# A change to a kernel

A Trainium2 kernel in raw Bass. Each change is traced through the code before it is run; then its result is given, and at the end why.

## The inputs

From the reference program:

~~~python
D_MODEL = 1024
BATCH = 1
SEQ = 256
DEPTH = 2
N_MIXERS = 2
N_RGLRU_LAYERS = (DEPTH + 1) // 2
N_DSA_LAYERS = DEPTH // 2
RMS_EPS = 1e-6
ROPE_THETA = 500000.0
LRU_W = D_MODEL
LRU_BLOCKS = 16
LRU_BW = LRU_W // LRU_BLOCKS
LRU_CONV = 4
LRU_C = 8.0
ATT_HEADS = 8
ATT_HD = 128
ATT_W = ATT_HEADS * ATT_HD
ATT_ROT = ATT_HD // 4
IDX_HEADS = 8
IDX_HD = 64
IDX_ROT = IDX_HD // 4
TOPK_MAX = 256
DSA_Q_BLOCK = 32
MEM_TOKENS = 256
MEM_HEADS = 4
MEM_HD = 128
MEM_W = MEM_HEADS * MEM_HD
D_FF = 2816
FFN_CONV = 3
LRU_IN_SIZES = (LRU_W, LRU_W, MEM_W)
DSA_IN_SIZES = (ATT_W, ATT_W, ATT_W, IDX_HEADS * IDX_HD, IDX_HD, IDX_HEADS, MEM_W)
LRU_IN = sum(LRU_IN_SIZES)
DSA_IN = sum(DSA_IN_SIZES)
kernel_name = "hybrid_rglru_dsa_memxattn_convffn"
~~~

The reference program's inputs, by name, type and shape:

~~~text
x: float32 [1, 256, 1024]
mem: float32 [1, 256, 1024]
positions: int32 [1, 256]
norm_mix: float32 [2, 1024]
norm_ffn: float32 [2, 1024]
mem_norm: float32 [1024]
final_norm: float32 [1024]
w_mem_kv: float32 [2, 1024, 1024]
w_ffn_up: float32 [2, 1024, 5632]
ffn_conv_w: float32 [2, 3, 5632]
ffn_conv_b: float32 [2, 5632]
w_ffn_down: float32 [2, 2816, 1024]
lru_w_in: float32 [1, 1024, 2560]
lru_conv_w: float32 [1, 4, 1024]
lru_conv_b: float32 [1, 1024]
lru_w_a: float32 [1, 16, 64, 64]
lru_b_a: float32 [1, 1024]
lru_w_x: float32 [1, 16, 64, 64]
lru_b_x: float32 [1, 1024]
lru_lambda: float32 [1, 1024]
lru_w_out: float32 [1, 1536, 1024]
dsa_w_in: float32 [1, 1024, 4168]
dsa_w_out: float32 [1, 1536, 1024]
~~~

## The kernel

This version passes the check below. Parts that the changes do not touch are left out, as marked.

~~~python
import math
from contextlib import ExitStack
import numpy as np
import concourse.bass as bass
from concourse import mybir
P = 128
S = 256
D = 1024
NT = S // P
KD = D // P
MEM_H, MEM_HD = 4, 128
MEM_W = MEM_H * MEM_HD
LRU_TAPS = 4
FF = 2816
FFN_TAPS = 3
# ... lines 16 to 21 left out
FC = 2 * FF // P
# ... lines 23 to 38 left out
        self.before = chans if kind == "chan" else toks
        self.after = self.before + 2
# ... lines 41 to 49 left out
        for turn, (kind, name) in enumerate(groups):
# ... lines 51 to 58 left out
GROUPS, START, U_END = place_groups()
U_OUT = (START["out0"], START["out1"])
U_FFN = (START["ffn0"], START["ffn1"])
RING = 3
C_MIX, C_FFN, C_MEM, C_LCW, C_LCB, C_BA, C_BX, C_LAM = 0, 16, 32, 40, 72, 80, 88, 96
C_MISC = 104
C_F = (C_FFN_W0, C_FFN_W1) = (C_MISC, C_MISC + (FFN_TAPS + 1) * FC)
NPRM = C_MISC + 2 * (FFN_TAPS + 1) * FC
def trunk(nc, x_in, mem_in, pos_in, norm_mix, norm_ffn, mem_norm, final_norm, w_mem_kv, w_ffn_up, ffn_conv_w,
          ffn_conv_b, w_ffn_down, lru_w_in, lru_conv_w, lru_conv_b, lru_w_a, lru_b_a, lru_w_x, lru_b_x,
          lru_lambda, lru_w_out, dsa_w_in, dsa_w_out, out):
# ... lines 70 to 72 left out
    with ExitStack() as ctx:
        def sb(name, shape, dt=fp32):
            return ctx.enter_context(nc.sbuf_tensor(name, shape, dt))
        def sem(name):
            return ctx.enter_context(nc.semaphore(name))
        w_raw = sb("w_raw", [P, RING, 2048])
        w_hi = sb("w_hi", [P, RING, 2048], f32r)
        w_lo = sb("w_lo", [P, RING, 2048], f32r)
        x = sb("x_res", [P, NT, D])
        hT = sb("hT", [P, KD, 2, S], f32r)
# ... lines 83 to 88 left out
        prm = sb("prm", [P, NPRM])
# ... lines 90 to 101 left out
        arena = sb("arena", [P, 12 * 1024])
        xn = scratch[:, :].rearrange("p (t d) -> p t d", t=NT)
        prob = scratch[:, 0:1024].rearrange("p (b n) -> p b n", b=2)
        probT = scratch[:, 1024:1536]
        chan_low = scratch[:, 1536:2048].rearrange("p (e s) -> p e s", e=2)
        def part(kib, n, pattern=None, **dims):
            v = arena[:, kib * 256:kib * 256 + n]
            return v.rearrange(pattern, **dims) if pattern else v
        B = [part(8 * n, 2048, "p (c s) -> p c s", c=KD) for n in range(6)]
# ... lines 111 to 117 stand in the diff
        turns = part(26, NT * 24, "p (t f) -> p t f", t=NT)
        wrap = part(27, NT * 24, "p (t f) -> p t f", t=NT)
        pos_i = part(28, NT).bitcast(i32)
        pos_f = part(29, NT)
        lam_t = part(30, 6 * KD, "p (r c) -> p r c", r=6)
        ffn_low = part(0, 1024, "p (c s) -> p c s", c=4)
        ffn_u = part(4, 1024, "p (c s) -> p c s", c=4)
        ffn_y = part(8, 1024, "p (c s) -> p c s", c=4)
        ffn_g = part(12, 512, "p (c s) -> p c s", c=2)
        ffn_p = part(14, 512, "p (c s) -> p c s", c=2)
        fill_low = part(20, 512, "p (e s) -> p e s", e=2)
        qk_tok = part(0, 4096, "p (t h d) -> p t h d", t=NT, h=2 * AH)
        v_tok = part(16, 2048, "p (t d) -> p t d", t=NT)
        qkT = part(24, 4096, "p (h s) -> p h s", h=2 * AH)
        ikT = part(28, 512, "p (e s) -> p e s", e=2)
        ikpad = part(30, 512, "p (t e d) -> p t e d", t=NT, e=2)
        iqT = part(32, 1024, "p (c s) -> p c s", c=4)
        iq_tok = part(36, 1024, "p (t h d) -> p t h d", t=NT, h=IH)
        score = part(40, 384)
        kbias = arena[:, 40 * 256 + 384:40 * 256 + 768]
        ikw_tok = part(43, 144, "p (t d) -> p t d", t=NT)
        top8 = arena[:, 43 * 256 + 144:43 * 256 + 160].rearrange("p (t d) -> p t d", t=NT)
        rope_t = part(44, 4 * 128 * NT // 2 * 2, "p (r n) -> p r n", r=4)
        fin_g = part(20, D)
        U = [ctx.enter_context(nc.psum_tensor(f"ps_u{n}", [P, 512], fp32)) for n in range(4)]
# ... lines 143 to 150 stand in the diff
        eps_ready, zeroed, consts, inv_ready, bd_zero = sem("eps_ready"), sem("zeroed"), sem("consts"), sem("inv_ready"), sem("bd_zero")
        prm_t, prm_ready = sem("prm_transposed"), sem("prm_ready")
        chain = sem("dve_chain")
        lam_exp, lam_ready = sem("lam_exp"), sem("lam_ready")
        trig_args, trig_ready = sem("trig_args"), sem("trig_ready")
        sq_s, std_s, rstd_s, xn_ready = (sem(n) for n in ("squares", "std", "rstd", "xn_ready"))
        n_tr, n_hi, n_lo = sem("norm_transposed"), sem("norm_hi"), sem("norm_lo")
        tile_done, res_done = sem("tile_done"), sem("res_done")
        lowed, summed, copied = sem("chan_lowed"), sem("chan_summed"), sem("tok_copied")
        cv_tap, cv_acc, xc_ready = sem("conv_tap"), sem("conv_acc"), sem("xc_ready")
        gate_mm, gate_sig = sem("gate_mm"), sem("gate_sig")
        l_exp, l_tanh, l_ix, l_a2, l_gain2, l_sqrt, l_bt, l_h, l_gelu, l_y, l_yhi, l_ylo = (
            sem("lru_" + n) for n in ("exp", "tanh", "ix", "a2", "gain2", "sqrt", "bt", "h", "gelu", "y", "yhi", "ylo"))
        at_s, at_sc, at_max, at_nmax, at_exp, at_rs, at_p, at_t, at_pt, at_o, at_hi, at_lo = (
            sem("att_" + n) for n in ("s", "sc", "max", "nmax", "exp", "rsum", "p", "t", "pt", "o", "hi", "lo"))
        ik_zero, rope_i, ik_copied = sem("ik_zero"), sem("rope_i"), sem("ik_copied")
        ix_tr, ix_trc, ix_mm, ix_relu, ix_acc = (sem("idx_" + n) for n in ("tr", "trc", "mm", "relu", "acc"))
        causal_s, top_s, bias_s, bias_ready = sem("causal"), sem("top"), sem("bias"), sem("bias_ready")
        rope_q, q_tr, q_trc = sem("rope_q"), sem("q_tr"), sem("q_trc")
        f_low, f_sum, f_tap, f_acc, f_conv, f_silu, f_prod, f_hi, f_lo = (
            [sem(f"ffn{l}_{n}") for l in range(2)]
            for n in ("lowed", "summed", "tap", "acc", "conv", "silu", "prod", "hi", "lo"))
        block = ctx.enter_context(nc.Block())
        def kxc(w, k0, k, c0, c):
            return k, c, w[k0 * P:(k0 + k) * P, c0:c0 + c].rearrange("(k p) c -> p k c", p=P)
# ... lines 176 to 195 left out
        for key, groups in GROUPS.items():
# ... lines 197 to 204 left out
        def unit_size(n):
            k, c, _ = units.get(n, (2, 1024, None)) if isinstance(n, int) else (2, 1024, None)
            return k * c
        def group(key, name):
            return next(g for g in GROUPS[key] if g.name == name)
        @block.sync
        def _(sp):
            def load(n, slot, k, c, src):
                if not isinstance(n, int) or n >= RING:
                    sp.wait_ge(lo_ready, n - (RING - 1))
                sp.dma_start(w_raw[:, slot, 0:k * c].rearrange("p (k c) -> p k c", k=k), src).then_inc(raw_in[slot], 16)
            x_v = x_in[0].rearrange("(t p) d -> p t d", p=P)
            for t in range(NT):
                sp.dma_start(x[:, t, :], x_v[:, t, :]).then_inc(x_in_s[t], 16)
            for n in range(2):
# ... lines 220 to 225 stand in the diff
            for w, src in enumerate((lru_w_a, lru_w_x)):
                two = src[0].rearrange("(c e) i d -> e i c d", e=2)
                for e in range(2):
                    sp.dma_start(w_bd[64 * e:64 * e + 64, w, :, 64 * e:64 * e + 64], two[e]).then_inc(bd_in_s, 16)
            def ffn_loads(l):
                first = U_FFN[l]
                def up(n, i, half, slot):
                    load(n, slot, 8, 256, w_ffn_up[l][:, ds(half * FF + i * 256, 256)].rearrange("(k p) c -> p k c", p=P))
                def down(n, i, slot):
                    load(n, slot, 2, 1024, w_ffn_down[l][ds(i * 256, 256), :].rearrange("(k p) c -> p k c", p=P))
                up(first, 0, 0, first % RING)
                up(first + 1, 0, 1, (first + 1) % RING)
                with sp.Fori(1, NPAIR) as i:
                    up(first - 1 + i * 3, i, 0, (first - 1) % RING)
                    up(first + i * 3, i, 1, first % RING)
                    down(first + 1 + i * 3, i - 1, (first + 1) % RING)
                down(first + 3 * NPAIR - 1, NPAIR - 1, (first + 3 * NPAIR - 1) % RING)
            for n in range(3, U_FFN[0]):
                load(n, n % RING, *units[n])
            ffn_loads(0)
            for n in range(START["fill2"], U_FFN[1]):
                load(n, n % RING, *units[n])
            ffn_loads(1)
            sp.dma_start(fin_g, final_norm.rearrange("(o d) -> o d", o=1).broadcast_to((P, D))).then_inc(fg_in_s, 16)
            out_v = out[0].rearrange("(t p) d -> p t d", p=P)
            for t in range(NT):
                sp.wait_ge(out_ready, t + 1)
                sp.dma_start(out_v[:, t, :], xn[:, t, :]).then_inc(out_s, 16)
            sp.wait_ge(out_s, 16 * NT)
        @block.gpsimd
        def _(pool):
            nc.gpsimd.memset(eps_t[:, :], EPS).then_inc(eps_ready, 1)
            nc.gpsimd.memset(ident[:, :], 0.0).then_inc(zeroed, 1)
# ... lines 259 to 264 stand in the diff
                ins = nc.gpsimd.memset(inv_t[:, :, f:f + 1], float(np.float32(v)))
            ins.then_inc(inv_ready, 1)
            for h in range(2):
                cs = slice(4 * h, 4 * h + 4)
                pool.wait_ge(gate_sig, 4 * h + 4)
                nc.gpsimd.tensor_tensor(iT[:, cs, :], iT[:, cs, :], xcT[:, cs, :], ALU.mult).then_inc(l_ix, 1)
# ... lines 271 to 287 left out
        def _(act):
            def copy(dst, src):
                return nc.scalar.activation(dst, src, ACT.Copy)
            def split_hi(n, slot=None, turn=None):
                if isinstance(n, int):
                    if n >= U_END:
                        return
                    slot, turn = n % RING, 16 * (n // RING + 1)
                act.wait_ge(raw_in[slot], turn)
                if not isinstance(n, int) or n >= RING:
                    act.wait_ge(unit_done, n - (RING - 1))
                size = unit_size(n)
                copy(w_hi[:, slot, 0:size], w_raw[:, slot, 0:size]).then_inc(hi_ready, 1)
            def load_table(func):
                nc.scalar.activation(warm[:, :], eps_t[:, :], func)
            def norm_stats(k, src, scrap):
                for t in range(NT):
                    if k == 0:
                        act.wait_ge(x_in_s[t], 16)
                    elif k == 1:
                        act.wait_ge(mem_in_s, 16)
# ... lines 309 to 314 left out
            def norm_hi(k, dst, gain, banks):
                for b in range(4):
                    act.wait_ge(n_tr, 4 * k + b + 1)
                    for e in range(2):
                        c = 2 * b + e
                        ins = nc.scalar.activation(dst[:, c, 0, :], banks[b][:, e * S:(e + 1) * S], ACT.Copy,
                                                   scale=prm[:, gain + c:gain + c + 1])
                    ins.then_inc(n_hi, 1)
            def chan_lows(g, banks=None, buf=chan_low):
                act.wait_ge(unit_done, g.unit + 1)
                for e in range(2):
                    if g.before:
                        act.wait_ge(summed, g.before + e - 1)
                    src = (banks or A[2 * g.pair:2 * g.pair + 2])[e]
                    copy(buf[:, e, :], src[:, S:2 * S]).then_inc(lowed, 1)
            def tok_copies(g, dsts, banks=None):
                act.wait_ge(unit_done, g.unit + 2)
                for t in range(NT):
                    src = (banks or A[2 * g.pair:2 * g.pair + 2])[t]
                    copy(dsts[t], src[:, 0:dsts[t].free_size()]).then_inc(copied, 1)
# ... lines 335 to 344 left out
            def turned_of(m):
# ... lines 346 to 349 left out
                copy(probT[:, 0:width], TURNED[:, 0:width]).then_inc(at_pt, 1)
            def values_hi(m):
                act.wait_ge(at_o, m + 1)
                copy(cat[:, cat_tile(m), 0, :], VALUES[:, 0:S]).then_inc(at_hi, 1)
            def heads(step, lo, hi_):
                if lo <= step - 2 < hi_:
                    values_hi(step - 2)
                if lo <= step - 1 < hi_:
# ... lines 358 to 381 stand in the diff
            split_hi(2)
            norm_stats(1, mem_tok, [junk, junk])
            def conv_taps(j):
                for c in (2 * j, 2 * j + 1):
                    act.wait_ge(summed, c + 1)
                    nc.scalar.activation(xcT[:, c, :], xbT[:, c, :], ACT.Identity, bias=prm[:, C_LCB + c:C_LCB + c + 1],
                                         scale=prm[:, C_LCW + 24 + c:C_LCW + 25 + c]).then_inc(cv_tap, 1)
            g0 = {g.name: g for g in GROUPS["l0"]}
            for j in range(4):
# ... lines 391 to 396 stand in the diff
            act.wait_ge(lam_exp, 1)
            nc.scalar.activation(lam_t[:, 1, :], lam_t[:, 0, :], ACT.Exp, scale=-1.0).then_inc(lam_exp, 1)
            act.wait_ge(trig_args, 1)
            nc.scalar.activation(trig[:, 0], ang[:, :, :], ACT.Sin)
            nc.scalar.activation(trig[:, 1], wrap[:, :, :], ACT.Sin).then_inc(trig_ready, 1)
            load_table(ACT.Sigmoid)
            for name in ("mq0", "mq1"):
                chan_lows(g0[name])
                split_hi(g0[name].unit + 3)
            for c in range(KD):
                act.wait_ge(gate_mm, c + 1)
                nc.scalar.activation(rT[:, c, :], U[c % 4][:, 0:S], ACT.Sigmoid, bias=prm[:, C_BA + c:C_BA + c + 1])
                nc.scalar.activation(iT[:, c, :], U[c % 4][:, S:2 * S], ACT.Sigmoid,
                                     bias=prm[:, C_BX + c:C_BX + c + 1]).then_inc(gate_sig, 1)
# ... lines 411 to 421 left out
            split_hi(g0["mk0"].unit + 3)
            decay(0)
            chan_lows(g0["mk1"])
            split_hi(g0["mk1"].unit + 3)
            decay(1)
            load_table(ACT.Sqrt)
            split_hi(g0["mv"].unit + 3)
# ... lines 429 to 434 left out
            split_hi(g0["mv"].unit + 4)
            for j in range(4):
                g = g0[f"gate{j}"]
                chan_lows(g)
                split_hi(g.unit + 3)
# ... lines 440 to 442 left out
            act.wait_ge(summed, g0["gate3"].after)
# ... lines 444 to 446 left out
            split_hi(U_OUT[0] + 3)
            for h in range(2):
                cs = slice(4 * h, 4 * h + 4)
                act.wait_ge(l_y, h + 1)
                copy(cat[:, cs, 0, :], xbT[:, cs, :]).then_inc(l_yhi, 1)
            def out_and_norm(l, k, gain, dst=hT):
                for j in range(l + 1 - l, 5) if l == 0 else range(5):
                    split_hi(U_OUT[l] + j + 3)
                load_table(ACT.Sqrt)
                norm_stats(k, x, [xn[:, 0, :], xn[:, 1, :]])
                split_hi(U_OUT[l] + 5 + 3)
            out_and_norm(0, 2, None)
            for i, g in enumerate(GROUPS["fill1"]):
                chan_lows(g, U[2 * i:2 * i + 2], fill_low)
                if i == 0:
                    norm_hi(2, hT, C_FFN, A)
                split_hi(g.unit + 3)
            def ffn(l):
                first = U_FFN[l]
                cw, cb = C_F[l], C_F[l] + FFN_TAPS * FC
                def turn(ahead, i):
                    return ((first + ahead) // RING + 1) * 16 + i * 16
                def half(i, h, unit, ahead):
# ... lines 470 to 501 stand in the diff
            g = GROUPS["fill2"][0]
            split_hi(g.unit + 3)
            tok_copies(g, [mv[:, t, :] for t in range(NT)], U[0:2])
            norm_hi(3, hT, C_MIX + KD, A)
            split_hi(g.unit + 4)
            g1 = {g.name: g for g in GROUPS["l1"]}
# ... lines 508 to 517 left out
            def idx_relu(steps):
                for step in steps:
# ... lines 520 to 523 left out
                    nc.scalar.activation(prob[:, step % 2, 0:2 * width], U[step % 4][:, 0:2 * width], ACT.Relu,
                                         scale=ID ** -0.5).then_inc(ix_relu, 1)
            def qk_turned(c):
                for b in range(4):
                    act.wait_ge(q_tr, 4 * c + b + 1)
                    h = 4 * c + 2 * (b % 2) + AH * (b // 2)
                    copy(qkT[:, h:h + 2, :].rearrange("p h s -> p (h s)"), U[b % 2][:, :]).then_inc(q_trc, 1)
            def dense(name, mid, end):
                g = g1[name]
                if g.kind == "chan":
                    chan_lows(g)
                    split_hi(g.unit + 3)
                else:
                    act.wait_ge(unit_done, g.unit + 1)
                    split_hi(g.unit + 3)
                    mid()
                    tok_copies(g, place(name))
                    split_hi(g.unit + 4)
                end()
            def nothing():
                pass
            dense("iq", nothing, nothing)
            dense("ikw", nothing, nothing)
            dense("mq0", nothing, nothing)
            dense("mq1", nothing, nothing)
            for b in range(3):
                act.wait_ge(ix_tr, b + 1)
                dst = ikT[:, :, :] if b == 2 else iqT[:, 2 * b:2 * b + 2, :]
                copy(dst.rearrange("p c s -> p (c s)"), U[b][:, :]).then_inc(ix_trc, 1)
            dense("v0", lambda: idx_relu((0, 1)), lambda: idx_relu((2, 3)))
            dense("q0", lambda: idx_relu((4, 5)), lambda: idx_relu((6, 7)))
            dense("k0", lambda: heads(4, 4, 16), lambda: heads(5, 4, 16))
            dense("q1", lambda: heads(6, 4, 16), lambda: heads(7, 4, 16))
            dense("k1", lambda: qk_turned(0), lambda: heads(8, 4, 16))
            dense("v1", lambda: heads(9, 4, 16), lambda: (qk_turned(1), heads(10, 4, 16)))
# ... lines 559 to 565 left out
        def _(dve):
# ... lines 567 to 572 left out
            def split_lo(n, slot=None):
                if isinstance(n, int):
                    if n >= U_END:
                        return
                    slot = n % RING
                size = unit_size(n)
                dve.wait_ge(hi_ready, n + 1)
                TT(w_lo[:, slot, 0:size], w_raw[:, slot, 0:size], w_hi[:, slot, 0:size].bitcast(fp32),
                   ALU.subtract).then_inc(lo_ready, 1)
# ... lines 582 to 595 left out
            def chan_sums(g, dsts, banks=None, buf=chan_low):
                for e in range(2):
                    dve.wait_ge(lowed, g.before + e + 1)
                    src = (banks or A[2 * g.pair:2 * g.pair + 2])[e]
                    TT(dsts[e], src[:, 0:S], buf[:, e, :], ALU.add).then_inc(summed, 1)
# ... lines 601 to 635 left out
            def residual(k, last_unit, t):
# ... lines 637 to 640 left out
                for n in range(2):
                    xs = x[:, t, 512 * n:512 * n + 512]
                    TT(xs, xs, A[2 * t + n][:, :], ALU.add).then_inc(res_done, 1)
# ... lines 644 to 650 left out
            split_lo(0)
            dve.wait_ge(prm_ready, 1)
            norm_lo(0, hT, C_MIX, A)
            split_lo(1)
            split_lo(2)
            for t in range(NT):
                norm_scale(1, t, mem_tok, mem_tok)
            def conv_sums(j):
                for tap in range(1, LRU_TAPS):
                    for c in (2 * j, 2 * j + 1):
# ... lines 661 to 665 left out
                        STT(xcT[:, c, tap:], xbT[:, c, 0:S - tap], prm[:, w:w + 1], xcT[:, c, tap:], ALU.mult,
                            ALU.add).then_inc(xc_ready if tap == LRU_TAPS - 1 else cv_acc, 1)
            def softplus():
                lam = prm[:, C_LAM:C_LAM + KD]
# ... lines 670 to 684 left out
            def angles():
                dve.wait_ge(pos_in_s, 16 * NT)
# ... lines 687 to 700 left out
                link(TS(turns, wrap, math.pi, -2 * math.pi, ALU.is_gt, ALU.mult))
                link(TT(wrap, wrap, turns, ALU.add))
                link(TS(wrap, wrap, top, -top, ALU.min, ALU.max))
                TS(ang, ang, top, -top, ALU.min, ALU.max).then_inc(trig_args, 1)
            g0 = {g.name: g for g in GROUPS["l0"]}
            for j in range(4):
# ... lines 707 to 712 stand in the diff
                if j == 1:
                    norm_lo(1, memT, C_MEM, U)
            softplus()
            for j in range(2):
                g = g0[f"mq{j}"]
                chan_sums(g, [mqT[:, 2 * j + e, :] for e in range(2)])
                split_lo(g.unit + 3)
            for j in range(2):
                g = g0[f"mk{j}"]
                chan_sums(g, [mkT[:, 2 * j + e, :] for e in range(2)])
                split_lo(g.unit + 3)
# ... lines 724 to 738 left out
            split_lo(g0["mv"].unit + 3)
            gain2(1)
            recurrence(0)
            split_lo(g0["mv"].unit + 4)
            for j in range(4):
                g = g0[f"gate{j}"]
                chan_sums(g, [gbT[:, 2 * j + e, :] for e in range(2)])
                split_lo(g.unit + 3)
# ... lines 747 to 751 left out
            split_lo(U_OUT[0] + 3)
# ... lines 753 to 757 left out
            for h in range(2):
                cs = slice(4 * h, 4 * h + 4)
                dve.wait_ge(l_yhi, h + 1)
                TT(cat[:, cs, 1, :], xbT[:, cs, :], cat[:, cs, 0, :].bitcast(fp32), ALU.subtract).then_inc(l_ylo, 1)
            for j in range(1, 5):
                split_lo(U_OUT[0] + j + 3)
            residual_norm(2, U_OUT[0] + 5)
            split_lo(U_OUT[0] + 5 + 3)
            for i, g in enumerate(GROUPS["fill1"]):
                chan_sums(g, [mkT[:, 2 * i + e, :] for e in range(2)], U[2 * i:2 * i + 2], fill_low)
                if i == 0:
                    norm_lo(2, hT, C_FFN, A)
                split_lo(g.unit + 3)
            def ffn(l):
                first = U_FFN[l]
                cw = C_F[l]
                def half(i, h, ahead):
                    for c in range(2):
# ... lines 776 to 782 stand in the diff
                        dve.wait_ge(f_tap[l], i * 4 + (k + 1))
                        STT(ffn_y[:, k, 1:], ffn_u[:, k, 0:S - 1], prm[:, ds(cw + FC + ch, 1)], ffn_y[:, k, 1:], ALU.mult,
                            ALU.add).then_inc(f_acc[l], 1)
                    for c in range(2):
                        ch = i * 2 + (h * (FC // 2) + c)
                        k = 2 * h + c
                        dve.wait_ge(f_acc[l], i * 4 + (k + 1))
                        STT(ffn_y[:, k, 2:], ffn_u[:, k, 0:S - 2], prm[:, ds(cw + ch, 1)], ffn_y[:, k, 2:], ALU.mult,
                            ALU.add).then_inc(f_conv[l], 1)
                def tail(i, ahead):
                    dve.wait_ge(f_silu[l], i + 1)
                    dve.wait_ge(f_conv[l], i * 4 + 4)
                    TT(ffn_p[:, :, :], ffn_g[:, :, :], ffn_y[:, 2:4, :], ALU.mult).then_inc(f_prod[l], 1)
                    if ahead is not None:
                        split_lo(first + ahead + i * 3, (first + ahead) % RING)
                    dve.wait_ge(f_hi[l], i + 1)
                    TT(cat[:, 0:2, 1, :], ffn_p[:, :, :], cat[:, 0:2, 0, :].bitcast(fp32), ALU.subtract).then_inc(f_lo[l], 1)
                half(0, 0, 3)
                half(0, 1, 4)
                tail(0, None)
                with dve.Fori(1, NPAIR - 1) as i:
                    half(i, 0, 2)
                    half(i, 1, 3)
# ... lines 806 to 813 stand in the diff
            split_lo(START["fill2"] + 3)
            norm_lo(3, hT, C_MIX + KD, A)
            split_lo(START["fill2"] + 4)
            ropes = [0]
            def rope(v, half, f0, done, count):
                heads_ = v.shape[2]
                a, b = v[:, :, :, 0:half], v[:, :, :, half:2 * half]
                sin, cos = (trig[:, r, :, f0:f0 + half].unsqueeze(2).broadcast_to((P, NT, heads_, half)) for r in range(2))
                n = NT * heads_ * half
# ... lines 823 to 830 left out
            def rope_chunk(name, count):
                h = 4 * int(name[1]) + (AH if name[0] == "k" else 0)
                dve.wait_ge(copied, g1[name].after)
# ... lines 834 to 858 left out
            g1 = {g.name: g for g in GROUPS["l1"]}
            def splits(name, mid):
                g = g1[name]
                split_lo(g.unit + 3)
                if g.units == 2:
                    mid()
                    split_lo(g.unit + 4)
# ... lines 866 to 870 left out
            dve.wait_ge(copied, g1["ikw"].after)
# ... lines 872 to 911 left out
            dve.wait_ge(fg_in_s, 16)
            for t in range(NT):
                norm_scale(5, t, None, None)
                STT(xn[:, t, :], x[:, t, :], rstd[:, t:t + 1], fin_g, ALU.mult, ALU.mult).then_inc(out_ready, 1)
        @block.tensor
        def _(pe):
            mm = nc.tensor.matmul
            def transpose(dst, src):
                return nc.tensor.transpose(dst, src, ident[0:src.shape[0], 0:src.shape[0]])
            def weights(n):
                pe.wait_ge(lo_ready, n + 1)
            def norm_transpose(k, src, banks):
                for t in range(NT):
                    pe.wait_ge(xn_ready, 2 * k + t + 1)
                for b in range(4):
                    for e in range(2):
                        c = 2 * b + e
                        for t in range(NT):
                            ins = transpose(banks[b][:, e * S + t * P:e * S + (t + 1) * P], src[:, t, c * P:(c + 1) * P])
                    ins.then_inc(n_tr, 1)
            def channel_ready(norm, k):
                if norm is not None:
                    pe.wait_ge(n_lo, 4 * norm + k // 2 + 1)
            def chan_major(slot, e, rhs, bank, norm=None):
                for k in range(8):
                    channel_ready(norm, k)
                    at = k * 256 + e * P
                    hi_args = (bank[:, :], w_hi[:, slot, at:at + P], rhs[:, k, :, :].rearrange("p a s -> p (a s)"))
                    lo_args = (bank[:, 0:S], w_lo[:, slot, at:at + P], rhs[:, k, 0, :])
# ... lines 941 to 943 left out
                    else:
                        mm(*lo_args, start=False, stop=False)
                        last = mm(*hi_args, start=False, stop=True)
                return last
            def tok_major(slot, width, ktiles, lhs, k0, first, last, banks, done=None, norm=None):
                cols = [(n, a, min(width, a + 512)) for n, a in enumerate(range(0, width, 512))]
                for t in range(NT):
                    for k in range(ktiles):
                        if t == 0:
                            channel_ready(norm, k0 + k)
                        hi_l = lhs[:, k0 + k, 0, t * P:(t + 1) * P]
                        lo_l = lhs[:, k0 + k, 1, t * P:(t + 1) * P]
                        for part_no, (l_, src) in enumerate(((hi_l, w_hi), (hi_l, w_lo), (lo_l, w_hi))):
                            for n, a, b in cols:
                                ins = mm(banks[t][n][:, 0:b - a], l_, src[:, slot, k * width + a:k * width + b],
                                         start=(first and k == 0 and part_no == 0),
                                         stop=(last and k == ktiles - 1 and part_no == 2))
                    if done is not None and t == 0:
                        ins.then_inc(done, 1)
                return ins
            def dense_unit(g, j, lhs, banks=None, norm=None):
                n = g.unit + j
                b0, b1 = banks or A[2 * g.pair:2 * g.pair + 2]
                weights(n)
                if g.kind == "chan":
                    chan_major(n % RING, 0, lhs, b0, norm)
                    ins = chan_major(n % RING, 1, lhs, b1)
                else:
                    ins = tok_major(n % RING, unit_size(n) // 4, 4, lhs, 4 * j, j == 0, j == 1, [[b0], [b1]], None, norm)
                ins.then_inc(unit_done, 1)
            def wait_evacuated(g):
                pe.wait_ge(summed if g.kind == "chan" else copied, g.after)
            def dense(key, name, lhs, mid=None, end=None, norm=None):
                groups = GROUPS[key]
                at = [g.name for g in groups].index(name)
                if at >= 2:
                    wait_evacuated(groups[at - 2])
                for j in range(groups[at].units):
                    dense_unit(groups[at], j, lhs, None, norm)
                    for do in (mid, end)[j + 2 - groups[at].units:][:1]:
                        if do is not None:
                            do()
            def out_units(l, lhs):
                for g in GROUPS["l0" if l == 0 else "l1"][-2:]:
# ... lines 988 to 997 stand in the diff
                    tok_major(n % RING, D, 2, lhs, k0, j == 0, last, [A[0:2], A[2:4]],
                              tile_done if last else None).then_inc(unit_done, 1)
            def scores(m):
                b = m % 2
                if m >= 2:
                    if is_mem(m - 2):
# ... lines 1004 to 1016 left out
            def turn(m):
                b = m % 2
                pe.wait_ge(at_p, m + 1)
                if m:
                    pe.wait_ge(at_pt, m)
                if is_mem(m):
                    for k in range(NT):
                        for t in range(NT):
                            ins = transpose(TURNED[:, k * S + t * P:k * S + (t + 1) * P],
                                            prob[:, b, t * S + k * P:t * S + (k + 1) * P])
                else:
                    for k in range(3):
                        ins = transpose(TURNED[:, k * P:(k + 1) * P], prob[:, b, k * P:(k + 1) * P])
                ins.then_inc(at_t, 1)
# ... lines 1031 to 1043 left out
                ins.then_inc(at_o, 1)
            def heads(step, lo, hi_):
                if lo <= step < hi_:
                    scores(step)
                if lo <= step - 2 < hi_:
                    values(step - 2)
# ... lines 1050 to 1066 stand in the diff
            pe.wait_ge(bd_in_s, 64)
            pe.wait_ge(n_lo, 8)
            for c in range(KD):
                pe.wait_ge(xc_ready, c + 1)
                if c >= 4:
                    pe.wait_ge(gate_sig, c - 3)
                mm(U[c % 4][:, 0:S], w_bd[:, 0, c, :], xcT[:, c, :], start=True, stop=True)
                mm(U[c % 4][:, S:2 * S], w_bd[:, 1, c, :], xcT[:, c, :], start=True, stop=True).then_inc(gate_mm, 1)
            for name in ("mk0", "mk1", "mv"):
                dense("l0", name, memT)
            for j in range(4):
                def step(j=j):
                    if j == 0:
                        pe.wait_ge(gate_sig, KD)
                        pe.wait_ge(copied, group("l0", "mv").after)
                        pe.wait_ge(summed, group("l0", "mk1").after)
                    heads(j, 0, MEM_H)
                dense("l0", f"gate{j}", hT, end=step)
            heads(4, 0, MEM_H)
            heads(5, 0, MEM_H)
            pe.wait_ge(at_lo, MEM_H)
            out_units(0, cat)
            for i, g in enumerate(GROUPS["fill1"]):
# ... lines 1090 to 1099 stand in the diff
                    chan_major(slot, 1, hT, U[2 * h + 1]).then_inc(unit_done, 1)
                def down(i, n, slot, first_, last_):
                    weights(n)
                    pe.wait_ge(f_lo[l], i + 1)
                    tok_major(slot, D, 2, cat, 0, first_, last_, [A[0:2], A[2:4]],
                              tile_done if last_ else None).then_inc(unit_done, 1)
                up(0, 0, first, first % RING, norm)
                up(0, 1, first + 1, (first + 1) % RING)
                up(1, 0, first + 2, (first + 2) % RING)
                up(1, 1, first + 3, first % RING)
                down(0, first + 4, (first + 1) % RING, True, False)
                with pe.Fori(2, NPAIR) as i:
                    up(i, 0, first - 1 + i * 3, (first - 1) % RING)
# ... lines 1113 to 1120 stand in the diff
            dense_unit(g, 1, memT, U[0:2])
            norm_transpose(3, xn, A)
            dense("l1", "iq", hT, norm=3)
            dense("l1", "ikw", hT)
            dense("l1", "mq0", hT)
            dense("l1", "mq1", hT)
            pe.wait_ge(rope_i, 2)
            pe.wait_ge(ik_copied, 1)
            pe.wait_ge(copied, g.after)
            iq_f = iq_tok[:, :, :, :].rearrange("p t h d -> p t (h d)")
            for b in range(3):
                for e in range(2):
                    for t in range(NT):
                        src = ikpad[:, t, e, :] if b == 2 else iq_f[:, t, (2 * b + e) * P:(2 * b + e + 1) * P]
                        ins = transpose(U[b][:, e * S + t * P:e * S + (t + 1) * P], src)
                ins.then_inc(ix_tr, 1)
            def idx_scores(steps):
                pe.wait_ge(ix_trc, 3)
                for step in steps:
# ... lines 1140 to 1143 left out
                    for e in range(2):
                        ins = mm(U[step % 4][:, e * width:(e + 1) * width], iqT[:, hp, t * P:(t + 1) * P],
# ... lines 1146 to 1148 left out
            def qk_turn(c, exps):
                pe.wait_ge(rope_q, 2 * c + 2)
                pe.wait_ge(at_exp, exps)
                for b in range(4):
# ... lines 1153 to 1155 left out
                    for e in range(2):
                        for t in range(NT):
                            ins = transpose(U[b % 2][:, e * S + t * P:e * S + (t + 1) * P],
                                            qk_f[:, t, (h + e) * P:(h + e + 1) * P])
                    ins.then_inc(q_tr, 1)
            def dsa_heads(step):
                def do():
                    if step == 4:
                        pe.wait_ge(ix_relu, IH)
                        pe.wait_ge(summed, group("l1", "mq1").after)
# ... lines 1166 to 1173 left out
            dense("l1", "v0", hT, lambda: idx_scores((0, 1)), lambda: idx_scores((2, 3)))
            dense("l1", "q0", hT, lambda: idx_scores((4, 5)), lambda: idx_scores((6, 7)))
            dense("l1", "k0", hT, dsa_heads(4), dsa_heads(5))
# ... lines 1177 to 1179 left out
            pe.wait_ge(copied, group("l1", "v1").after)
# ... lines 1181 to 1203 left out
~~~

## The check

Each version is built for the chip and then run in the instruction-level simulator with its race detector on. The run must end, and the outputs must be finite and agree with the reference within bounds. A version can fail by a data race, a semaphore race, a deadlock, NaN or inf, wrong values, a read of memory that it has not written, or a refusal by the build. The simulator fills memory that was never written with NaN and refuses most reads of bytes that still belong to an earlier tile.

## Change 1, to the kernel above

~~~diff
--- before.py
+++ after.py
@@ -111,7 +111,7 @@
         xbT, xcT, rT, iT, gbT, tT = B
         w_bd = part(40, 2048, "p (w c n) -> p w c n", w=2, c=KD)
         rows = part(16, 640, "p (r c) -> p r c", r=5)
-        junk = part(16, 1024)
+        junk = part(20, 1024)
         mem_tok = part(32, 2048, "p (t d) -> p t d", t=NT)
         inv_t = part(24, NT * 24, "p (t f) -> p t f", t=NT)
         ang = part(25, NT * 24, "p (t f) -> p t f", t=NT)
@@ -143,8 +143,8 @@
         A = [ctx.enter_context(nc.psum_tensor(f"ps_a{n}", [P, 512], fp32)) for n in range(4)]
         SCORES, TURNED, VALUES = U[0:2], U[2], U[3]
         x_in_s = [sem(f"x_loaded{t}") for t in range(NT)]
-        mem_in_s, rows_in_s, pos_in_s, bd_in_s, fg_in_s = (
-            sem(n) for n in ("mem_loaded", "rows_loaded", "pos_loaded", "bd_loaded", "fg_loaded"))
+        mem_in_s, gain_in_s, rows_in_s, taps_in_s, pos_in_s, bd_in_s, fg_in_s = (
+            sem(n) for n in ("mem_loaded", "gain_loaded", "rows_loaded", "taps_loaded", "pos_loaded", "bd_loaded", "fg_loaded"))
         raw_in = [sem(f"raw_loaded{n}") for n in range(RING)]
         out_ready, out_s = sem("out_ready"), sem("out_stored")
         hi_ready, lo_ready, unit_done = sem("hi_ready"), sem("lo_ready"), sem("unit_done")
@@ -220,6 +220,13 @@
                 load(n, n, *units[n])
             sp.dma_start(mem_tok[:, :, :], mem_in[0].rearrange("(t p) d -> p t d", p=P)).then_inc(mem_in_s, 16)
             load(2, 2, *units[2])
+            for l in range(2):
+                taps = ffn_conv_w[l].rearrange("k (r c) -> (k r) c", c=P)
+                nw = FFN_TAPS * FC
+                sp.dma_start(rows[:, 1 + 2 * l, :], taps[0:P]).then_inc(taps_in_s, 16)
+                sp.dma_start(rows[0:nw - P, 2 + 2 * l, :], taps[P:nw]).then_inc(taps_in_s, 16)
+                sp.dma_start(rows[nw - P:nw - P + FC, 2 + 2 * l, :],
+                             ffn_conv_b[l].rearrange("(r c) -> r c", c=P)).then_inc(taps_in_s, 16)
             for t in range(NT):
                 sp.dma_start(pos_i[:, t:t + 1], pos_in[0, t * P:(t + 1) * P].rearrange("(p o) -> p o", o=1)).then_inc(pos_in_s, 16)
             sp.wait_ge(bd_zero, 1)
@@ -259,6 +266,10 @@
             pool.wait_ge(zeroed, 1)
             nc.gpsimd.affine_select(out=ident[:, :], in_=ident[:, :], compare_op=ALU.not_equal, fill=1.0, base=0,
                                     pattern=[[-1, P]], channel_multiplier=1).then_inc(consts, 1)
+            for v, at, n in ((norm_ffn, 16, 16), (mem_norm, 32, 8), (lru_conv_w, 40, 32), (lru_conv_b, 72, 8),
+                             (lru_b_a, 80, 8), (lru_b_x, 88, 8), (lru_lambda, 96, 8)):
+                flat = {1: "(r c) -> r c", 2: "a (r c) -> (a r) c", 3: "a b (r c) -> (a b r) c"}[len(v.shape)]
+                pool.dma_start(rows[at:at + n, 0, :], v.rearrange(flat, c=P)).then_inc(rows_in_s, 16)
             nc.gpsimd.memset(w_bd[:, :, :, :], 0.0).then_inc(bd_zero, 1)
             freqs = [THETA ** (-f / AROT) for f in range(0, AROT, 2)] + [THETA ** (-f / IROT) for f in range(0, IROT, 2)]
             for f, v in enumerate(freqs):
@@ -358,24 +369,13 @@
                     turned_of(step - 1)
                 if lo <= step < hi_:
                     exp_of(step)
-            vecs = [(norm_mix, 0, 16), (norm_ffn, 16, 16), (mem_norm, 32, 8), (lru_conv_w, 40, 32), (lru_conv_b, 72, 8),
-                    (lru_b_a, 80, 8), (lru_b_x, 88, 8), (lru_lambda, 96, 8)]
-            for v, at, n in vecs:
-                flat = {1: "(r c) -> r c", 2: "a (r c) -> (a r) c", 3: "a b (r c) -> (a b r) c"}[len(v.shape)]
-                act.dma_start(rows[at:at + n, 0, :], v.rearrange(flat, c=P)).then_inc(rows_in_s, 16)
-            for l in range(2):
-                taps = ffn_conv_w[l].rearrange("k (r c) -> (k r) c", c=P)
-                nw = FFN_TAPS * FC
-                act.dma_start(rows[:, 1 + 2 * l, :], taps[0:P]).then_inc(rows_in_s, 16)
-                act.dma_start(rows[0:nw - P, 2 + 2 * l, :], taps[P:nw]).then_inc(rows_in_s, 16)
-                act.dma_start(rows[nw - P:nw - P + FC, 2 + 2 * l, :],
-                              ffn_conv_b[l].rearrange("(r c) -> r c", c=P)).then_inc(rows_in_s, 16)
+            act.dma_start(rows[0:16, 0, :], norm_mix.rearrange("a (r c) -> (a r) c", c=P)).then_inc(gain_in_s, 16)
             act.wait_ge(eps_ready, 1)
             load_table(ACT.Sqrt)
             norm_stats(0, x, [xn[:, 0, :], xn[:, 1, :]])
             split_hi(0)
             act.wait_ge(prm_t, 1)
-            copy(prm[:, :], U[0][:, 0:NPRM]).then_inc(prm_ready, 1)
+            copy(prm[:, 0:16], U[0][:, 0:16]).then_inc(prm_ready, 1)
             act.wait_ge(prm_ready, 1)
             norm_hi(0, hT, C_MIX, A)
             split_hi(1)
@@ -391,6 +391,10 @@
                 g = g0[f"x{j}"]
                 chan_lows(g)
                 split_hi(g.unit + 3)
+                if j == 0:
+                    act.wait_ge(prm_t, 2)
+                    copy(prm[:, 16:], U[1][:, 16:NPRM]).then_inc(prm_ready, 1)
+                    act.wait_ge(prm_ready, 2)
                 conv_taps(j)
                 if j == 1:
                     norm_hi(1, memT, C_MEM, U)
@@ -470,32 +474,36 @@
                     act.wait_ge(unit_done, unit + 1)
                     for c in range(2):
                         copy(ffn_low[:, 2 * h + c, :], U[2 * h + c][:, S:2 * S]).then_inc(f_low[l], 1)
-                    split_hi(first + ahead + i * 3, (first + ahead) % RING, turn(ahead, i))
+                    if ahead is not None:
+                        split_hi(first + ahead + i * 3, (first + ahead) % RING, turn(ahead, i))
                     for c in range(2):
                         ch = i * 2 + (h * (FC // 2) + c)
                         act.wait_ge(f_sum[l], i * 4 + (2 * h + c + 1))
                         nc.scalar.activation(ffn_y[:, 2 * h + c, :], ffn_u[:, 2 * h + c, :], ACT.Identity,
                                              bias=prm[:, ds(cb + ch, 1)], scale=prm[:, ds(cw + 2 * FC + ch, 1)]).then_inc(f_tap[l], 1)
-                def tail(i, ahead):
+                def tail(i, ahead, used):
                     act.wait_ge(f_conv[l], i * 4 + 2)
                     nc.scalar.activation(ffn_g[:, :, :], ffn_y[:, 0:2, :], ACT.Silu).then_inc(f_silu[l], 1)
                     if ahead is not None:
                         split_hi(first + ahead + i * 3, (first + ahead) % RING, turn(ahead, i))
+                    if used:
                         act.wait_ge(unit_done, first + 2 + i * 3)
                     act.wait_ge(f_prod[l], i + 1)
                     copy(cat[:, 0:2, 0, :], ffn_p[:, :, :]).then_inc(f_hi[l], 1)
                 half(0, 0, first, 3)
                 half(0, 1, first + 1, 4)
-                tail(0, None)
+                tail(0, None, False)
                 with act.Fori(1, NPAIR - 1) as i:
                     half(i, 0, first - 1 + i * 3, 2)
                     half(i, 1, first + i * 3, 3)
-                    tail(i, 4)
+                    tail(i, 4, True)
                 i = NPAIR - 1
                 half(i, 0, first - 1 + 3 * i, 2)
-                half(i, 1, first + 3 * i, 3)
-                tail(i, 4)
+                half(i, 1, first + 3 * i, None)
+                tail(i, None, True)
                 load_table(ACT.Sqrt)
+                split_hi(first + 3 + 3 * i)
+                split_hi(first + 4 + 3 * i)
             ffn(0)
             norm_stats(3, x, [xn[:, 0, :], xn[:, 1, :]])
             split_hi(START["fill2"] + 2)
@@ -707,6 +715,7 @@
                 g = g0[f"x{j}"]
                 chan_sums(g, [xbT[:, 2 * j + e, :] for e in range(2)])
                 split_lo(g.unit + 3)
+                dve.wait_ge(prm_ready, 2)
                 conv_sums(j)
                 if j == 0:
                     angles()
@@ -776,7 +785,8 @@
                         dve.wait_ge(f_low[l], i * 4 + (2 * h + c + 1))
                         TT(ffn_u[:, 2 * h + c, :], U[2 * h + c][:, 0:S], ffn_low[:, 2 * h + c, :],
                            ALU.add).then_inc(f_sum[l], 1)
-                    split_lo(first + ahead + i * 3, (first + ahead) % RING)
+                    if ahead is not None:
+                        split_lo(first + ahead + i * 3, (first + ahead) % RING)
                     for c in range(2):
                         ch = i * 2 + (h * (FC // 2) + c)
                         k = 2 * h + c
@@ -806,8 +816,10 @@
                     tail(i, 4)
                 i = NPAIR - 1
                 half(i, 0, 2)
-                half(i, 1, 3)
-                tail(i, 4)
+                half(i, 1, None)
+                tail(i, None)
+                split_lo(first + 3 + 3 * i)
+                split_lo(first + 4 + 3 * i)
             ffn(0)
             residual_norm(3, U_FFN[0] + 3 * NPAIR - 1)
             split_lo(START["fill2"] + 2)
@@ -988,10 +1000,10 @@
                     wait_evacuated(g)
                 for j, k0 in enumerate(out_order):
                     n = U_OUT[l] + j
+                    if l == 0 and k0 in (0, 4):
+                        pe.wait_ge(l_ylo, k0 // 4 + 1)
                     if k0 == 0:
-                        if l == 0:
-                            pe.wait_ge(l_ylo, 2)
-                        else:
+                        if l == 1:
                             pe.wait_ge(at_lo, 16)
                     weights(n)
                     last = j == 5
@@ -1050,17 +1062,20 @@
                 if lo <= step - 1 < hi_:
                     turn(step - 1)
             pe.wait_ge(consts, 1)
-            pe.wait_ge(rows_in_s, 16 * 14)
+            norm_transpose(0, xn, A)
+            pe.wait_ge(gain_in_s, 16)
+            transpose(U[0][:, 0:16], rows[0:16, 0, :]).then_inc(prm_t, 1)
+            dense("l0", "x0", hT, norm=0)
+            pe.wait_ge(rows_in_s, 16 * 7)
+            pe.wait_ge(taps_in_s, 16 * 6)
             nw2 = (FFN_TAPS + 1) * FC - P
-            transpose(U[0][:, 0:C_MISC], rows[0:C_MISC, 0, :])
+            transpose(U[1][:, 0:C_MISC], rows[0:C_MISC, 0, :])
             for l in range(2):
-                transpose(U[0][:, C_F[l]:C_F[l] + P], rows[:, 1 + 2 * l, :])
-                last = transpose(U[0][:, C_F[l] + P:C_F[l] + P + nw2], rows[0:nw2, 2 + 2 * l, :])
+                transpose(U[1][:, C_F[l]:C_F[l] + P], rows[:, 1 + 2 * l, :])
+                last = transpose(U[1][:, C_F[l] + P:C_F[l] + P + nw2], rows[0:nw2, 2 + 2 * l, :])
             last.then_inc(prm_t, 1)
-            norm_transpose(0, xn, A)
-            dense("l0", "x0", hT, norm=0)
             dense("l0", "x1", hT)
-            pe.wait_ge(prm_ready, 1)
+            pe.wait_ge(prm_ready, 2)
             norm_transpose(1, mem_tok, U)
             for name in ("x2", "x3", "mq0", "mq1"):
                 dense("l0", name, hT)
@@ -1090,10 +1105,12 @@
                 dense_unit(g, 0, memT, U[2 * i:2 * i + 2])
                 if i == 0:
                     norm_transpose(2, xn, A)
-            def ffn(l, norm):
+            def ffn(l, norm, fillers=()):
                 first = U_FFN[l]
                 def up(i, h, n, slot, norm_=None):
                     weights(n)
+                    if fillers and isinstance(i, int) and i == 0:
+                        pe.wait_ge(summed, fillers[h].after)
                     if not (isinstance(i, int) and i == 0):
                         pe.wait_ge(f_sum[l], i * 4 - 4 + (2 * h + 2))
                     chan_major(slot, 0, hT, U[2 * h], norm_)
@@ -1113,8 +1130,7 @@
                     up(i, 1, first + i * 3, first % RING)
                     down(i - 1, first + 1 + i * 3, (first + 1) % RING, False, False)
                 down(NPAIR - 1, first + 3 * NPAIR - 1, (first + 3 * NPAIR - 1) % RING, False, True)
-            pe.wait_ge(summed, GROUPS["fill1"][-1].after)
-            ffn(0, 2)
+            ffn(0, 2, GROUPS["fill1"])
             pe.wait_ge(f_sum[0], 4 * NPAIR)
             g = GROUPS["fill2"][0]
             dense_unit(g, 0, memT, U[0:2])
~~~

### Trace

1. Hunks in order.
 - `junk` moves from KiB 16 to KiB 20 of `arena`.
 - Semaphores `gain_in_s` and `taps_in_s` are added.
 - SP takes six tap/bias DMAs into `rows[:, 1..4, :]`.
 - Pool takes seven DMAs into `rows[16:104, 0, :]`.
 - ACT keeps one DMA into `rows[0:16, 0, :]`, copies `prm[:, 0:16]` from U[0], and later copies `prm[:, 16:]` from U[1] inside j == 0.
 - ACT's ffn: the last `half`/`tail` pass `None`, `used` guards the unit wait, and two splits move behind the Sqrt table load.
 - DVE: a `prm_ready` 2 wait before `conv_sums`; the same two splits move.
 - PE: `l_ylo` is waited in two parts in `out_units`; the parameter transposes are split over U[0] and U[1]; per-pair filler waits in `up`.

2. Does the moved `junk` hit live bytes? `part(20, 1024)` is arena elements 5120 to 6143. `rows` is 4096 to 4735, `inv_t` starts at 6144, and `mem_tok` at 8192. The remaining overlap is the upper half of `rT` (KiB 16 to 23), `fill_low` and `fin_g`. `rT` is written by ACT after `gate_mm`, behind the norm 1 squares, for each of which ACT waits through `sq_s`. The move is also needed: `rows` is now read by PE after x0, while `norm_stats(1, mem_tok, [junk, junk])` may already be writing. At KiB 16 that would have collided; at KiB 20 it is disjoint.

3. Are all `rows` bytes written before they are read? Vectors: norm_mix 0–15, norm_ffn 16–31, mem_norm 32–39, conv_w 40–71, conv_b 72–79, b_a 80–87, b_x 88–95, lambda 96–103. That is 104 = C_MISC with no gap. FC = 44, so nw = 132; the second tap row takes partitions 0–3 and the bias 4–47, and nw2 = 176 − 128 = 48 matches. Seven Pool DMAs give 112 = `16 * 7`; six SP DMAs give 96 = `16 * 6`; one ACT DMA gives 16. Every wait is for the full total of its semaphore, so no partial count of one DMA can stand in for another. This meets the DMA page of the Trainium skill, which says that only the full increment means that all data landed. The big transpose reads `rows[0:C_MISC, 0, :]`, including partitions 0–15, which the earlier `gain_in_s` wait on PE covers.

4. Operand legality: the Pool DMAs are same-dtype copies of 128-element rows from DRAM to SBUF, with no PSUM operand. `flat` selects on rank with the same expressions as before, and norm_mix keeps its rank-2 form. `transpose(U[0][:, 0:16], rows[0:16, 0, :])` uses `ident[0:16, 0:16]`, behind `pe.wait_ge(consts, 1)`. NPRM = 104 + 352 = 456 columns, inside one 512-column bank.

5. Who reads `prm` early? `norm_hi(0)` and `norm_lo(0)` use columns 0–7, filled by the first copy under `prm_ready` 1. Columns 16 and up are first read by `conv_taps(0)` on ACT (C_LCW, C_LCB), after `act.wait_ge(prm_ready, 2)`, and by `conv_sums(0)` on DVE after its own wait for 2. `norm_hi(1)` with C_MEM is at j == 1, `softplus` is after the loop, and the gate biases are later. All lie behind 2.

6. PSUM: U[0] is written by PE, then read by ACT after `prm_t` 1. The second set goes to U[1], so PE does not write the bank ACT is copying. U[1] is read after `prm_t` 2, which only the last transpose raises. PE completes in order, as the TensorE page of the Trainium skill states for matmuls, and a transpose is a matmul there. `norm_transpose(1, mem_tok, U)` rewrites all four banks behind `pe.wait_ge(prm_ready, 2)`, thus after both copies.

7. Could the new start deadlock? PE: norm transposes, gain transpose, x0, then the rows waits. ACT: `prm_t` 1, copy, `norm_hi(0)`, splits 1 and 2, `norm_stats(1)`, `chan_lows(x0)` needing `unit_done` 1, and split 3 needing raw slot 0 at 32 and `unit_done` 1. Load 3 needs `lo_ready` 1 and lies behind SP's `bd_zero` wait. Pool raises `bd_zero` after merely issuing its DMAs. Then ACT waits for `prm_t` 2, which PE reaches after x0 without anything further from ACT. DVE performs `chan_sums(x0)` and split 3 before its wait for 2. The chain closes without a cycle.

8. ffn last trip. With `with act.Fori(1, NPAIR - 1)` and 2816/256 = 11 pairs, i = 10 is the last. At i = 9 the splits reach first+31 (`tail(9, 4)`), and `half(10, 0, 2)` splits first+32, the last down unit. So PE's last units need nothing that was postponed. ACT's `tail(10, None, True)` still waits `unit_done` ≥ first+32, which is down(9) = unit first+31 finished, before overwriting `cat[:, 0:2, 0, :]`. For i = 0 `used` is False, equal to the old `None` path; for i = 1 the wait is first+5, after unit first+4 = down(0). These match.

9. Postponed splits: n = first+33 and first+34 as ints, in the same order on ACT and DVE, so `hi_ready` and `lo_ready` still count units in sequence. Unit first+33 needs `unit_done` first+31 and unit first+34 needs first+32; PE supplies both without these splits. SP's load of first+34 needs `lo_ready` first+32, already met. DVE reaches its `split_lo` after `f_lo`, so down(10) is not blocked. START["fill2"]+2 then follows as first+35, provided fill2 follows the 33 ffn units, as the old ahead values 3 and 4 also imply. For l = 1 the `n >= U_END` test handles numbers past the end as before.

10. `out_units` for l = 0: k0 = 0 needs `l_ylo` 1, tiles 0–3; k0 = 4 needs 2, tiles 4–7. DVE raises one count per four tiles, in order. `out_order` is left out. The old single wait at k0 == 0 puts the other LRU tiles behind 0, but only an order with 6 before 4 would expose tile 6. No printed line shows such an order. Does a later write rely on the full wait? ACT's `ffn_low` and `cat` writes come after ffn units, which PE issues after k0 = 4; closed.

11. Filler waits. `chan_sums` for fill1 group i uses `U[2 * i:2 * i + 2]`; `up(0, h)` writes U[2h] and U[2h+1] after `summed` ≥ `fillers[h].after`. Pair h = 0 may be overwritten while group 1 is still in U[2], U[3]: disjoint banks. ACT's copies of columns S:2S precede `summed` through `lowed`, so both readers are finished. Group 1's wait still precedes any later PE read of its `mkT` values. `up(0, 0)` needs unit `first`, split in the residual phase, and `n_lo` through norm 2, both before DVE's group 1 work; no cycle.

12. `fill_low` is KiB 20–21 and the ffn buffers are KiB 0–15, so the earlier start shares no scratch between `ffn_low` and the filler group. The A banks are first rewritten in down(0), after `channel_ready` for norm 2 passed in `up(0, 0)`.

13. No fault remains. The riskiest new access is PE's late read of `rows` beside the norm 1 square scrap; it closes at `junk = part(20, 1024)`. Next is the overlapped rewrite of U[0:2], closed by `pe.wait_ge(summed, fillers[h].after)`. The remaining doubt is the unseen `out_order`. The forecast is that the version passes.

Verdict before the run: it passes the check (chance of passing: 91 in 100).

### Result

The version passed the check.

## Why change 1 passed

A near version failed with a data race:

~~~text
RaceCondition: Single-core race (core 0)
WRITE(arena) without proper synchronization with prior op WRITE(arena) that updates rows_loaded to 16, but this WRITE only waited on rows_loaded >= 0. The prior op is SDMA packets on SWDGE queue 0 (qPoolDynamic) engines 0,1,2,3,4,5,6,7,8,9,10,11,12,13,14,15 (#0 on engine 0).
Prior Instruction I-265 :  PL DMACopy out=[dt.float32@arena_set+200704:[[12288, 16], [1, 128]]] in=[dt.float32@in_norm_ffn_dram_set:[[128, 16], [1, 128]]] queue=qPoolDynamic mode=Copy oob_is_err=True cce_op=AluOpType.bypass single_packet=False ant_dge_precooked=False  update:S[rows_loaded]+=16
[cut]
~~~

From that version to this one:

~~~diff
--- before.py
+++ after.py
@@ -112,5 +112,5 @@
         w_bd = part(40, 2048, "p (w c n) -> p w c n", w=2, c=KD)
         rows = part(16, 640, "p (r c) -> p r c", r=5)
-        junk = part(16, 1024)
+        junk = part(20, 1024)
         mem_tok = part(32, 2048, "p (t d) -> p t d", t=NT)
         inv_t = part(24, NT * 24, "p (t f) -> p t f", t=NT)
~~~

The riskiest point is the square scrap of the memory norm, `norm_stats(1, mem_tok, [junk, junk])`. Before the change, ACT ran it after `act.wait_ge(prm_t, 1)`. PE raised that semaphore only after `pe.wait_ge(rows_in_s, 16 * 14)` and the transposes of all of `rows`, so a shared address was safe.

Now the first `prm_t` covers only the norm_mix rows, and ACT waits for `prm_t` 2 only inside `j == 0`, after the squares. The other `rows` DMAs and PE's late transposes can therefore overlap the squares. `junk = part(20, 1024)` keeps them apart: `rows` is elements 4096 to 4735, `junk` 5120 to 6143.

The near version differs only in `junk = part(16, 1024)`. Its message names I-265, the norm_ffn DMA, at arena+200704. Read as elements, 200704 − 16 × 12288 = 4096, the first element of `rows` on partition 16. The later write "only waited on rows_loaded >= 0". It is not named and is likely ACT's square write.

The deciding rule is in the message: a write over a DMA's destination must be synchronized with that DMA, as by a wait for its semaphore or, as `prm_t` was before the change, for an increment raised behind such a wait. The DMA page agrees that only the full increment shows that the data landed.

On a chip. No chip run of this version is shown, and a pass in the simulator leaves that open.

The trace in hindsight. Step 2 decided it: it saw that `junk` at KiB 16 would collide and at KiB 20 does not. It named PE's late read; the near run reports the write against the norm_ffn DMA.

One false statement, also in step 2: "The remaining overlap is the upper half of `rT` (KiB 16 to 23), `fill_low` and `fin_g`". `v_tok = part(16, 2048, ...)` also covers KiB 16 to 23, so it overlaps too. It belongs to layer 1, far later.

Step 10 rested on the left-out `out_order`, and step 9 on the left-out placement of `fill2`. The pass settles both doubts for the simulator, as well as the cycles asked about in steps 7 and 11.

To carry over. When one wait on a batch of loads is split so that consumers start earlier, list every buffer that shares the batch's address range and check whether its writer was ordered only through the old wait.
